# A change to a kernel

A Trainium2 kernel in raw Bass. Each change is traced through the code before it is run; then its result is given, and at the end why.

## The inputs

From the reference program:

~~~python
D_MODEL = 1024
BATCH = 1
SEQ = 512
DEPTH = 2
DEC_BATCH = 8
DEC_SEQ = 1
PAST_LEN = 2048
PAGE_SIZE = 128
MIX_HALF = D_MODEL // 2
SC_WIDTH = MIX_HALF
SC_K = 3
GLA_HEADS = 4
GLA_DV = MIX_HALF // GLA_HEADS
GLA_DK = GLA_DV // 2
GLA_RANK = 16
GLA_TAU = 16.0
GLA_CHUNK = 16
FOX_HEADS = 8
FOX_HD = MIX_HALF // FOX_HEADS
Q_BLOCK = 128
FOX_BIAS_LO = 3.0
FOX_BIAS_HI = 12.0
CF_WIDTH = MIX_HALF
CF_K = 31
D_FF = ((8 * D_MODEL + 3 * 256 - 1) // (3 * 256)) * 256
DN_ALPHA = (2 * DEPTH) ** 0.25
DN_BETA = (8 * DEPTH) ** -0.25
EPS = 1e-5
AB_SPLITS = (SC_WIDTH, SC_WIDTH, SC_WIDTH, GLA_HEADS * GLA_DK, GLA_HEADS * GLA_DK, GLA_HEADS * GLA_DV, GLA_HEADS * GLA_DV, GLA_RANK)
CD_SPLITS = (FOX_HEADS * FOX_HD, FOX_HEADS * FOX_HD, FOX_HEADS * FOX_HD, FOX_HEADS, CF_WIDTH, CF_WIDTH)
F32 = jnp.float32
kernel_name = 'hybrid_conv_gla_fox_conformer_step'
~~~

The reference program's inputs, by name, type and shape:

~~~text
x_prompt: float32 [1, 512, 1024]
x_sample: float32 [8, 1, 1024]
state_conv_a: float32 [8, 2, 512]
state_gla: float32 [8, 4, 64, 128]
cache_k: float32 [160, 128, 8, 64]
cache_v: float32 [160, 128, 8, 64]
cache_logf: float32 [160, 128, 8]
state_conv_d: float32 [8, 30, 512]
page_table: int32 [8, 16]
ab_w_in: float32 [1024, 3088]
ab_conv_w: float32 [3, 512]
gla_w_gate2: float32 [16, 256]
gla_b_gate: float32 [256]
gla_norm_g: float32 [128]
ab_w_out: float32 [1024, 1024]
cd_w_in: float32 [1024, 2568]
fox_b_f: float32 [8]
cf_conv_w: float32 [31, 512]
cf_conv_b: float32 [512]
cf_ln_g: float32 [512]
cf_ln_b: float32 [512]
cd_w_out: float32 [1024, 1024]
ffn_w_in: float32 [2, 1024, 5632]
ffn_w_out: float32 [2, 2816, 1024]
ln_g: float32 [2, 2, 1024]
ln_b: float32 [2, 2, 1024]
~~~

## The kernel

This version passes the check below. Parts that the changes do not touch are left out, as marked.

~~~python
from contextlib import ExitStack
import numpy as np
import concourse.bass as bass
from concourse import mybir
F32 = mybir.dt.float32
F32R = mybir.dt.float32r
BF16 = mybir.dt.bfloat16
I32 = mybir.dt.int32
ALU = mybir.AluOpType
ACT = mybir.ActivationFunctionType
AX = mybir.AxisListType.X
P = 128
D = 1024
KD = D // P
# ... lines 15 to 17 left out
HT = T // 2
# ... lines 19 to 24 left out
HALF_KF = KF // 2
# ... lines 26 to 31 stand in the diff
CLAMPED = "VectorE clamps the table to the cache's pages, and the sync engine waits for that"
# ... lines 33 to 42 left out
CD_GROUPS = (CD_Q, CD_GATE, CD_K, CD_GATE, CD_V)
# ... lines 44 to 59 stand in the diff
for _name, _w in _PARAMS:
    PARAM_AT[_name] = _n
    _n += _w
PARAM_COLS = _n
CONST_AT = {"ident": 0, "ones": 128, "later": 256, "scan": 384, "pick": 896, "causal": 904, "rows": 1032, "batch": 1040}
CONST_COLS = 904 + 128 + 8 + 4
IMASK_COLS = LEVELS * 64 + 128
def bass_hybrid_step(nc, A, O):
    with ExitStack() as ctx:
# ... lines 69 to 71 left out
        def sem(name):
            return ctx.enter_context(nc.semaphore(name))
# ... lines 74 to 92 left out
        par = keep("par", [P, PARAM_COLS])
        con = keep("con", [P, CONST_COLS])
        mean = at("mean", [P, T], small[0])
        imask = keep("imask", [P, IMASK_COLS], I32)
        table = keep("table", [1, NB * PAGES], I32)
        ident_b = keep("ident_b", [P, P], BF16)
        causal_b = keep("causal_b", [P, P], BF16)
        o_rstd = small[0]
        rstd = keep("rstd", [P, T])
# ... lines 102 to 111 left out
        tiny = keep("tiny", [P, 16])
# ... lines 113 to 120 left out
        ident = con[:, 0:128]
        ones = con[:, 128:256]
# ... lines 123 to 191 left out
        prob = at("prob", [P, 2, 2, 512], o_xs + 8192)
# ... lines 193 to 197 left out
        ps = ctx.enter_context(nc.psum_tensor("ps", [P, 8, 512], F32))
# ... lines 199 to 214 left out
        ln_part = sem("ln_part")
        ln_added = sem("ln_added")
        ln_middle = sem("ln_middle")
        ln_squared = sem("ln_squared")
# ... lines 219 to 222 left out
        ln_veps = sem("ln_veps")
# ... lines 224 to 229 stand in the diff
        cd_scaled, cd_done = sem("cd_scaled"), sem("cd_done")
# ... lines 231 to 256 left out
        s_ready, neg_max, exp_done, p_ready, p_turned, pt_copied, pv_done, o_evac = (
            sem(n) for n in ("s_ready", "neg_max", "exp_done", "p_ready", "p_turned", "pt_copied", "pv_done", "o_evac"))
# ... lines 259 to 267 left out
        m_part, m_rows, r_ready, past_copied, l_copied = (
            sem(n) for n in ("m_part", "m_rows", "r_ready", "past_copied", "l_copied"))
# ... lines 270 to 272 left out
        PH = {}
# ... lines 274 to 280 left out
        def halves(ap):
            return ap.rearrange("p (h n) -> p h n", h=2)
        @block.sync
        def _(sp):
# ... lines 285 to 333 left out
            def page_slots(first, behind):
                for u in range(first, behind):
# ... lines 336 to 338 left out
                    sp.wait_ge(pages_free, u + 1)
                    for g in range(4):
                        sp.dma_start(pages[:, u % 4, g, :], cache[bass.ds(of_batch[0][4 * (u % 4) + g], 1)].rearrange("o p n -> p (o n)"))\
# ... lines 342 to 348 stand in the diff
            beside = 4 * NB + 4 + sum(VALUES_BEHIND.values())
            page_slots(issued, beside)
            sp.wait_ge(slot_used, SPLIT + PH["cd_in"][0] + TILES_CD)
            sp.dma_start(conv_state[:], A["conv_d_state"]).then_inc(state_in, 16)
# ... lines 353 to 356 left out
            with sp.Fori(0, 11) as i:
                weights("f1_in", i)
# ... lines 359 to 365 stand in the diff
            sp.wait_ge(logf_sent, 16)
            sp.wait_ge(conv_sent, 16)
        @block.scalar
        def _(act):
# ... lines 370 to 422 left out
                m, at = (4 * i + j + 1) * tiles // slots - 1, PARAM_AT["ln_gb"] + 16 * LN_OF[idx]
# ... lines 424 to 470 left out
            def scaled_row(idx, k):
                at = PARAM_AT["ln_gb"] + 16 * LN_OF[idx] + 2 * k
                act.wait_ge(ln_scaled, LN_BASE[idx] + k + 1)
                nc.scalar.activation(x[:, k, :], x[:, k, :], ACT.Identity, bias=par[:, at + 1:at + 2],
                                     scale=par[:, at:at + 1]).then_inc(ln_out, 1)
# ... lines 476 to 486 left out
                product(name, lambda i, j: after_tile(2 * i + j // 2) if j % 2 == 1 else None, peeled=2)
# ... lines 488 to 497 stand in the diff
                    t = gate_0 if first else gate_t
                    at = 2 if first else 0
                    act.wait_ge(gate_scaled, m0 + m + 1)
                    nc.scalar.activation(t[:], t[:], ACT.Silu, bias=wgb[:, at, 1:2]).then_inc(gate_ready, 1)
                def hidden(m, first=False):
# ... lines 503 to 642 left out
            def forget_logits(h):
                act.wait_ge(f_sum, 2 * h + 2)
                nc.scalar.activation(frow[0][:, HT * h:HT * h + HT], ps[:, 4, 0:HT], ACT.Identity,
                                     bias=par_of("b_f", 1)).then_inc(f_read, 1)
# ... lines 647 to 649 left out
            def forget_gates():
                act.wait_ge(f_read, 4)
                link(nc.scalar.activation(frow[1][:], frow[0][:], ACT.Abs))
                link(nc.scalar.activation(frow[1][:], frow[1][:], ACT.Exp, scale=-1.0))
                link(nc.scalar.activation(frow[2][:], frow[1][:], ACT.Ln, bias=1.0))
                nc.scalar.activation(frow[3][:], frow[2][:], ACT.Exp, scale=-1.0).then_inc(f_log, 1)
            def shifted(i, j, done, func=ACT.Identity):
                act.wait_ge(cd_scaled, done + 1)
                dst = pj2[:, CD_GROUPS[i] + j, :]
                nc.scalar.activation(dst, dst, func, bias=wgb[:, 4 * i + j, 1:2]).then_inc(cd_done, 1)
            def gate_shifted(t):
                act.wait_ge(cd_scaled, 4 + 4 * (t // 2) + t + 1)
                dst = pj2[:, CD_GATE + t, :]
                nc.scalar.activation(dst, dst, ACT.Sigmoid, bias=wgb[:, GATE_TILES[t], 1:2]).then_inc(cd_done, 1)
            def score_rows_of(part):
                act.wait_ge(pages_free, 16 * part + 20)
                act.wait_ge(kt_done, part)
                nc.scalar.activation(score_rows[:], ps[:, 5 + 2 * part, :], ACT.Copy).then_inc(ks_copied, 1)
            def cached_exps(part):
                act.wait_ge(s_shifted, part + 1)
                nc.scalar.activation(s_all[:, 4 * part:4 * part + 4], s_all[:, 4 * part:4 * part + 4], ACT.Exp).then_inc(p_all, 1)
            def exps(n):
                w, b = P * (UNIT_TILES[n % 4] + 1), n % 2
                act.wait_ge(neg_max, n + 1)
                if n >= 2:
                    act.wait_ge(p_turned, n - 1)
                for h2 in range(2):
                    last = nc.scalar.activation(prob[:, b, h2, 0:w], ps[:, h2, 0:w], ACT.Exp, bias=tiny[:, 2 * b + h2:2 * b + h2 + 1],
                                                accum_out=tiny[:, 4 + 2 * b + h2:5 + 2 * b + h2])
                last.then_inc(exp_done, 1)
            def probabilities(n):
                w, b = P * (UNIT_TILES[n % 4] + 1), n % 2
                act.wait_ge(r_ready, n + 1)
                for h2 in range(2):
                    last = nc.scalar.activation(prob[:, b, h2, 0:w], prob[:, b, h2, 0:w], ACT.Copy,
                                                scale=tiny[:, 8 + 2 * b + h2:9 + 2 * b + h2])
                last.then_inc(p_ready, 1)
            def at_slot(i, j):
                if (i, j) == (4, 3):
                    exps(0)
                if i == 0:
# ... lines 691 to 694 left out
                    else:
# ... lines 696 to 702 stand in the diff
                elif i == 2:
# ... lines 704 to 712 stand in the diff
                    scaled_row(1, 2 * j + 1)
# ... lines 714 to 720 left out
            def value_tokens(c):
                act.wait_ge(v_turned, c + 2)
                nc.scalar.activation(vtok2[:, c, :], ps[:, (2, 3, 4, 2)[c], :], ACT.Copy).then_inc(v_tok, 1)
# ... lines 724 to 738 left out
            def conv_out():
                g, b = par_of("cf_g", 4), par_of("cf_lb", 4)
                for k in range(4):
                    act.wait_ge(cv_scaled, k + 1)
                    nc.scalar.activation(pj2[:, CD_GATE + k, :], pj2[:, CD_GATE + k, :], ACT.Silu,
                                         bias=b[:, k:k + 1], scale=g[:, k:k + 1]).then_inc(cv_out, 1)
# ... lines 745 to 747 left out
            def evacuate(pair):
                act.wait_ge(pv_done, 4 * pair + 4)
                nc.scalar.activation(pj2[:, CD_Q + pair, 0:TP], ps[:, 4, :], ACT.Copy).then_inc(o_evac, 1)
            for n in range(STEPS):
# ... lines 752 to 754 left out
# ... lines 755 to 761 stand in the diff
# ... lines 762 to 781 left out
        def _(pool):
# ... lines 783 to 914 left out
# ... lines 915 to 920 stand in the diff
            pe.sem_inc(pages_free, 4)
            def idle_products(count):
                for _ in range(count):
                    nc.tensor.matmul(ps[:, 7, 0:264], q_wide[:, 0, 0:P], q_wide[:].rearrange("p a n -> p (a n)")[:, 0:264], start=True, stop=True)
            pe.wait_ge(dve_own, 1)
            idle_products(5)
# ... lines 927 to 939 left out
            def product(name, split=None, idx=None, ln=None, rows=x_rows, order=range(KD), behind_tile=None, behind_body=None,
                        behind_slot=None, inside=None, within=None):
                s, slots, t, _ = PH[name]
                hi, lo = rows
                end = T if ln is None else TX
                def body(i, first_slots=False, behind=None, within=None):
                    for j in range(4):
# ... lines 947 to 955 left out
                        if name in BLOCKS:
                            par2, tile, first, lastk = j // 2, t // 2 + i, j % 2 == 0, j % 2 == 1
# ... lines 958 to 1020 left out
            def product_halves(name, split, rows, first, behind=None):
                s, _, t, _ = PH[name]
                hi, lo = rows
                for half in range(2):
                    for j in range(4):
                        pe.wait_ge(w_rest, s + 4 * half + j + 1)
                        for t2 in range(2):
# ... lines 1028 to 1030 left out
                            for k in range(4):
                                if j == 0 and t2 == 0:
                                    pe.wait_ge(x_split, split + 4 * half + k + 1)
                                mm = three(out, j % 2, 4 * (first ^ half) + k, 4 * t2 + k, hi, lo, k == 0, k == 3)
                            mm.then_inc(slot_used if t2 else half_done, 1)
                            if half == 0 and behind:
                                behind(2 * j + t2)
            def mean_sums(idx):
# ... lines 1039 to 1047 stand in the diff
                for r in range(2):
                    for h in range(2):
                        mm = nc.tensor.matmul(ps[:, 4 + h, 0:HT], ones, sq[:, r, HT * h:HT * h + HT], start=r == 0, stop=r == 1)
                mm.then_inc(ln_var, 1)
            def sums(idx):
                j, base = LN_OF[idx], LN_BASE[idx]
                pe.wait_ge(ln_part, j + 1)
# ... lines 1055 to 1258 left out
            def turn_scores(part):
                pe.wait_ge(ks_copied, part + 1)
                pe.wait_ge(s_ready_all, part)
                for s in range(4):
                    mm = nc.tensor.transpose(ps[:, 6, P * s:P * s + P], score_rows[:, P * s:P * s + P], ident)
                mm.then_inc(kt_done, 1)
            def scores(n):
                pair, tt = n // 4, UNIT_TILES[n % 4]
                w = P * (tt + 1)
                if n == 0:
                    pe.wait_ge(acc_free[0], PH["cd_in"][2] // 2 + 10 + 1)
                    pe.wait_ge(rows_ready, 1)
                    pe.wait_ge(cd_done, 12)
                else:
                    pe.wait_ge(exp_done, n)
                for h2 in range(2):
                    r0 = 64 * h2
                    nc.tensor.matmul(ps[:, h2, 0:w], pj2[r0:r0 + 64, CD_Q + pair, P * tt:P * tt + P],
                                     pj2[r0:r0 + 64, CD_K + pair, 0:w], start=True, stop=False)
                for h2 in range(2):
                    r0 = 64 * h2 + 32 * (pair % 2)
                    nc.tensor.matmul(ps[:, h2, 0:w], left_rows[r0:r0 + 32, P * tt:P * tt + P],
                                     right_rows[pair // 2][r0:r0 + 32, 0:w], start=False, stop=False)
                for h2 in range(2):
                    mm = nc.tensor.matmul(ps[:, h2, P * tt:w], ident_b[:], causal_b[:], start=False, stop=True)
# ... lines 1284 to 1294 stand in the diff
                for u in range(first, first + VALUES_BEHIND.get(m, 0)):
                    value_slot(u)
                if (i, j) == (1, 1):
                    pe.wait_ge(later_in, 1)
                    pe.wait_ge(ln_centered, LN_BASE[1] + KD)
                    for h in range(2):
# ... lines 1301 to 1303 left out
                        mm = nc.tensor.matmul(out, ones, lf_later[:, 8 * h:8 * h + 8, :].rearrange("p g n -> p (g n)"),
                                              start=False, stop=True)
                    mm.then_inc(later_sum, 1)
                if i == 2 and j % 2 == 0:
# ... lines 1308 to 1322 stand in the diff
                if s == 0:
                    if b == 1:
                        pe.wait_ge(decay_ready, 1)
                    elif b == 5:
                        turn_scores(0)
                    pe.wait_ge(q_staged, b + 1)
                first, last = b % 4 == 0, b % 4 == 3
                pe.wait_ge(page_in[s], 64 * b + 64)
                for pair in range(4):
                    for g in range(4):
                        mm = nc.tensor.matmul(ps[32 * g:32 * g + 32, 5 + 2 * (b // 4), P * s:P * s + P],
                                              q_wide[:, b % 2, 32 * pair:32 * pair + 32], pages[:, s, g, P * pair:P * pair + P],
                                              start=first and s == 0 and pair == 0, stop=last and s == 3 and pair == 3)
                mm.then_inc(pages_free, 1)
# ... lines 1337 to 1343 left out
            def maxima_cast(part, bank):
                pe.wait_ge(m_diag, part + 1)
                nc.tensor.matmul(ps[:, bank, 256:288], ones[0:32, :], small_b[0:32, 0:32], start=True, stop=True).then_inc(m_cast, 1)
# ... lines 1347 to 1351 left out
            def values_turned(c):
# ... lines 1353 to 1359 left out
                for h in range(4):
                    mm = nc.tensor.transpose(ps[:, (2, 3, 4, 2)[c], P * h:P * h + P], pj2[:, CD_V + h, P * c:P * c + P], ident)
                mm.then_inc(v_turned, 1)
            def turned(n):
                pe.wait_ge(p_ready, n + 1)
                if n == 0:
                    pe.wait_ge(v_tok, 5)
                else:
                    pe.wait_ge(pt_copied, n)
                for h2 in range(2):
                    for c in range(UNIT_TILES[n % 4] + 1):
                        mm = nc.tensor.transpose(ps[:, 2 + h2, P * c:P * c + P], prob[:, n % 2, h2, P * c:P * c + P], ident)
                mm.then_inc(p_turned, 1)
            def outputs(n):
                pair, tt = n // 4, UNIT_TILES[n % 4]
# ... lines 1375 to 1417 left out
            used = sum(VALUES_BEHIND.values())
            value_slot(used)
            for c in range(3):
                values_turned(c)
# ... lines 1422 to 1434 stand in the diff
                    value_slot(used)
# ... lines 1436 to 1453 left out
            def deviations_cast():
                pe.wait_ge(root_ready, 3)
                pe.wait_ge(acc_free[1], PH["f1_out"][2] // 2 + 3 + 2)
                for c, t, behind in ((0, 0, P), (1, P, 2 * P), (2, 2 * P, HT), (2, HT, 3 * P), (3, 3 * P, TP), (4, TP, T)):
                    row = t - min(P * c, T - P)
# ... lines 1459 to 1467 stand in the diff
            own = [0]
# ... lines 1469 to 1473 left out
            for free in (acc_free[0], acc_free[1], hid_ready):
                dve.sem_inc(free, 1)
# ... lines 1476 to 1485 left out
            def residual_and_center(name, idx):
                s, slots, t, tiles = PH[name]
                base = LN_BASE[idx]
                done = 0
                for m in range(tiles):
# ... lines 1491 to 1503 left out
                    if m >= 4:
                        first = done
# ... lines 1506 to 1510 left out
                        if m < 7:
                            dve.wait_ge(ln_centered, base + done)
                            if m == 4:
                                link(V.tensor_tensor(rstd[:], x[:, CENTERED[0], :], x[:, CENTERED[1], :], ALU.add))
                                first = 2
                            for i in range(first, done):
                                last = V.tensor_tensor(rstd[:], rstd[:], x[:, CENTERED[i], :], ALU.add)
# ... lines 1518 to 1521 left out
            def residual(name, idx):
# ... lines 1523 to 1525 left out
                for m in range(tiles):
                    dve.wait_ge(slot_used, SPLIT + s + (m + 1) * slots // tiles)
                    V.scalar_tensor_tensor(out=halves(x[:, m, :]), in0=halves(x[:, m, :]), scalar=ALPHA, in1=acc(m),
                                           op0=ALU.mult, op1=ALU.add).then_inc(acc_free[m % 2], 1)
# ... lines 1530 to 1537 stand in the diff
                                        xh[:, :, T:TX].bitcast(F32), ALU.subtract).then_inc(gb_split, 1)
# ... lines 1539 to 1544 stand in the diff
                if m % 2:
# ... lines 1546 to 1552 left out
            def second_halves(name, idx):
                s, _, t, _ = PH[name]
                at = PARAM_AT["ln_gb"] + 16 * LN_OF[idx]
                hi = {0: 2, 1: 3, 3: 5}[idx] * KD
                for m in range(KD):
                    of_half(name, 1, m)
                    dve.wait_ge(acc_free[m % 2], (t + KD + m) // 2 + 1)
                    V.tensor_tensor(halves(x[:, m, :]), halves(x[:, m, :]), acc(m), ALU.add).then_inc(acc_free[m % 2], 1)
# ... lines 1561 to 1568 stand in the diff
                                        xh[:, :, T:TX].bitcast(F32), ALU.subtract).then_inc(gb_split, 1)
# ... lines 1570 to 1575 stand in the diff
            def center(idx, ks):
                for k in ks:
                    V.scalar_tensor_tensor(out=halves(x[:, k, :]), in0=ps[:, 6:8, 0:HT], scalar=-1.0 / D,
                                           in1=halves(x[:, k, :]), op0=ALU.mult, op1=ALU.add).then_inc(ln_centered, 1)
            def add_squares(idx):
                dve.wait_ge(ln_sq, LN_BASE[idx] + KD)
                link(V.tensor_tensor(sq[:, 0:4, :], sq[:, 0:4, :], sq[:, 4:8, :], ALU.add))
                V.tensor_tensor(sq[:, 0:2, :], sq[:, 0:2, :], sq[:, 2:4, :], ALU.add).then_inc(ln_sq_added, 1)
            def inverse_deviation(idx):
                dve.wait_ge(ln_std, LN_OF[idx] + 1)
# ... lines 1586 to 1588 left out
            def mean_taken(dst, j, at, copied, count):
                V.tensor_copy(wgb[:, at, :], ps[:, 2 * j + 1, HT:HT + 2]).then_inc(wgb_ready, 1)
                dve.wait_ge(wgb_ready, copied)
                V.scalar_tensor_tensor(out=halves(dst), in0=halves(mean[:]), scalar=wgb[:, at, 0:1], in1=acc(j),
                                       op0=ALU.mult, op1=ALU.subtract).then_inc(acc_free[j], 1)
                dve.wait_ge(acc_free[j], count)
            def scaled(dst):
                return V.scalar_tensor_tensor(out=dst, in0=dst, scalar=-1.0, in1=rstd[:], op0=ALU.mult, op1=ALU.mult)
            def normalise_last(idx):
                base = LN_BASE[idx]
                dve.wait_ge(ln_squared, 1)
# ... lines 1600 to 1618 stand in the diff
                    dve.wait_ge(x_hi, lo + k + 1)
                    V.tensor_tensor(xl[:, k, 0:T], src(k), xh[:, k, 0:T].bitcast(F32), ALU.subtract).then_inc(x_split, 1)
            def x_rows(k):
                return x[:, k, :]
            def hidden(name, idx):
                s, _, t, _ = PH[name]
# ... lines 1625 to 1770 left out
            def sample_keys(part):
                dve.wait_ge(vb_sum, part + 1)
                for b in range(4 * part, 4 * part + 4):
                    for h2 in range(2):
                        r = slice(64 * h2, 64 * h2 + 64)
                        last = V.tensor_tensor(gla_kv[r, b], ps[r, 4 + b % 4, 0:256].rearrange("p (a v) -> p a v", a=2),
# ... lines 1777 to 1838 left out
            def chunk_state(c):
# ... lines 1840 to 1842 left out
                for hp in range(2):
                    for h2 in range(2):
# ... lines 1845 to 1848 left out
                        else:
                            last = V.scalar_tensor_tensor(out=gla_s[r, c, hp, :], in0=gla_s[r, c - 1, hp, :],
# ... lines 1851 to 1905 left out
            def taken(m):
                dve.wait_ge(slot_used, m + (SPLIT + PH["cd_in"][0] + 1))
                V.tensor_copy(wgb[:, m, :], ps[:, 2 * (m % 2) + 1, HT:HT + 2]).then_inc(wgb_ready, 1)
                dve.wait_ge(wgb_ready, m + (44 + 1))
                if m < 4:
                    V.tensor_scalar(wgb[:, m, 1:2], wgb[:, m, 1:2], 64 ** -0.5, None, ALU.mult)
                V.scalar_tensor_tensor(out=halves(tile_of(m)), in0=halves(mean[:]), scalar=wgb[:, m, 0:1], in1=acc(m),
                                       op0=ALU.mult, op1=ALU.subtract).then_inc(acc_free[m % 2], 1)
            def of_rows(m):
                dst = tile_of(m)
                dve.wait_ge(acc_free[m % 2], m // 2 + (CD0 + 2))
                ins = V.scalar_tensor_tensor(out=dst, in0=dst, scalar=-(64 ** -0.5) if m < 4 else -1.0, in1=rstd[:],
                                             op0=ALU.mult, op1=ALU.mult)
                if m // 4 in (1, 3) and m % 2:
                    link(ins)
                else:
                    ins.then_inc(cd_scaled, 1)
# ... lines 1923 to 1933 left out
            for g in range(PAGES - 3, -1, -1):
# ... lines 1935 to 1944 stand in the diff
                last = V.tensor_copy(qblk[r, :, :, h2], pj2[r, CD_Q:CD_Q + 4, TP:T])
            link(last)
            def stage_query(b):
# ... lines 1948 to 1952 left out
                at_ = 8 * (b % 4)
                V.tensor_copy(wide[:, :, at_:at_ + 2], qblk[:, :, b:b + 1, :].rearrange("p a o c -> p a (o c)")).then_inc(q_staged, 1)
# ... lines 1955 to 1957 left out
            def forget_gates(part):
# ... lines 1959 to 2009 left out
            def taps(count, tiles):
                for _ in range(count):
                    left = [t for t in range(tiles) if tapped[t] < CF_TAPS]
                    if not left:
                        return
                    t = min(left, key=lambda t: (tap_of[t], t))
                    j = tapped[t]
                    out = pj2[:, CD_GATE + t, 0:TP]
                    if j == 0:
                        ins = V.tensor_scalar(out, upad[:, t, 0:TP], wd[:, t, 0:1], par_of("cf_b", 4)[:, t:t + 1], ALU.mult, ALU.add)
                    else:
                        dve.wait_ge(d_tap, tap_of[t])
                        ins = V.scalar_tensor_tensor(out=out, in0=upad[:, t, j:j + TP], scalar=wd[:, t, j:j + 1], in1=out,
                                                     op0=ALU.mult, op1=ALU.add)
                    ins.then_inc(d_tap, 1)
                    taps_issued[0] += 1
                    tapped[t], tap_of[t] = j + 1, taps_issued[0]
# ... lines 2027 to 2030 left out
            def maxima_diagonal(part, bank):
                dve.wait_ge(m_rows, part + 1)
                link(V.tensor_reduce(small_c[0:32, 0:1], ps[0:32, bank, P:2 * P], AX, ALU.max))
                V.tensor_scalar(small_b[0:32, 0:32], ident[0:32, 0:32], small_c[0:32, 0:1], None, ALU.mult).then_inc(m_diag, 1)
            def shift(part, bank):
                dve.wait_ge(m_cast, part + 1)
                rows = sa[:, 32 * part:32 * part + 32]
                V.tensor_tensor(rows, rows, ps[:, bank, 256:288][:, :, None].to_broadcast([P, 32, PAGES + 1]), ALU.subtract)\
                    .then_inc(s_shifted, 1)
            def stage_p(b):
                if b >= 2:
                    dve.wait_ge(pages_free, 4 * b + 32)
                    past_at = 8 * ((b - 2) % 4)
                    V.memset(p_blocks[:, b % 2, :, past_at:past_at + 8], 0.0)
                at_ = 8 * (b % 4)
                V.tensor_copy(p_blocks[:, b % 2, :, at_:at_ + 8],
                              s_all[:, b:b + 1, :, 0:PAGES].rearrange("p o h g -> p g (o h)")).then_inc(p_staged, 1)
            def weight_rest(m):
# ... lines 2049 to 2051 left out
                dve.wait_ge(w_rounded, n + 1)
                V.tensor_tensor(wl[:, slot % SPLIT, 0:KD * P], raw[:, slot, 0:KD * P], wh[:, slot % SPLIT, 0:KD * P].bitcast(F32),
                                ALU.subtract).then_inc(w_rest, 1)
            def unit_max(n):
                dve.wait_ge(s_ready, n + 1)
                V.tensor_reduce(tiny[:, n % 2 * 2:n % 2 * 2 + 2], ps[:, 0:2, 0:P * (UNIT_TILES[n % 4] + 1)], AX, ALU.max, negate=True).then_inc(neg_max, 1)
            def inverse_sum(n):
                b = n % 2 * 2
                dve.wait_ge(exp_done, n + 1)
                V.reciprocal(tiny[:, 8 + b:10 + b], tiny[:, 4 + b:6 + b]).then_inc(r_ready, 1)
            for i in range(1, 5):
                for j in range(4):
                    taken(4 * i + j)
                    of_rows(4 * i + j)
# ... lines 2066 to 2073 left out
                    if (i, j) == (1, 1):
                        dve.wait_ge(later_sum, 1)
                        V.tensor_copy(decay[:].rearrange("p b h g -> p g (b h)"),
                                      ps[:, 6:8, :].rearrange("p k (g n) -> p (k g) n", g=8)).then_inc(decay_ready, 1)
# ... lines 2078 to 2114 stand in the diff
                    dve.wait_ge(pv_all, part)
# ... lines 2116 to 2131 left out
            def conv_center(h):
                dve.wait_ge(cv_mean, h + 1)
                for k in range(4):
                    row = pj2[:, CD_GATE + k, cols(h)]
                    last = V.scalar_tensor_tensor(out=row, in0=ps[:, 6 - h, 0:HT], scalar=-1.0 / 512, in1=row, op0=ALU.mult, op1=ALU.add)
# ... lines 2137 to 2140 left out
            def sample_outputs():
# ... lines 2142 to 2144 left out
                for h2 in range(2):
# ... lines 2146 to 2150 left out
                    link(V.tensor_tensor(acc_o, of(self_p[r, :]), pj2[r, CD_V:CD_V + 4, TP:T], ALU.mult))
                    link(V.tensor_tensor(acc_o, acc_o, cached, ALU.add))
# ... lines 2153 to 2165 stand in the diff
                if n == 9:
# ... lines 2167 to 2169 left out
                if n in STAGED_IN:
                    if STAGED_IN[n] == 4:
                        dve.wait_ge(p_all, 2)
                    stage_p(STAGED_IN[n])
                if n == 13:
                    mask_values(1)
                elif n == 14:
                    sample_outputs()
                taps(min(3, STEP_TAPS[n]), 4)
                if n < STEPS - 1:
                    inverse_sum(n + 1)
                taps(max(0, STEP_TAPS[n] - 3), 4)
                if n in (CONV_AT + 1, CONV_AT + 2):
                    conv_center(n - CONV_AT - 1)
            assert tapped == [CF_TAPS] * 4
            dve.wait_ge(o_evac, 4)
            for k in range(4):
                dve.wait_ge(x_hi, 4 * KD + 1 + k)
                V.tensor_tensor(fox_lo[:, k, :], pj2[:, CD_Q + k, :], fox_hi[:, k, :].bitcast(F32), ALU.subtract).then_inc(x_split, 1)
# ... lines 2189 to 2208 left out
LN_BASE = [0, 8, None, 16, 24]
LN_OF = [0, 1, None, 2, 3]
# ... lines 2211 to 2283 left out
    par = np.zeros((P, PARAM_COLS), np.float32)
# ... lines 2285 to 2336 left out
~~~

## The check

Each version is built for the chip and then run in the instruction-level simulator with its race detector on. The run must end, and the outputs must be finite and agree with the reference within bounds. A version can fail by a data race, a semaphore race, a deadlock, NaN or inf, wrong values, a read of memory that it has not written, or a refusal by the build. The simulator fills memory that was never written with NaN and refuses most reads of bytes that still belong to an earlier tile. The race detector takes semaphore waits and drains, with what follows from them, as order. Queue order serves between TensorE's matmuls and transposes, except in the row-tile case below; on another engine it does not order a compute instruction's write after an earlier compute instruction's read, whatever the distance. It also counts as data races, when nothing orders them, two engines on one PSUM bank and 32-partition quadrant, reads included; two matmuls from different row tiles of one tiling mode into one bank and quadrant; and two Pool instructions in which different Q7 cores both read or both write the same 16 partitions, the cores being counted from each operand's start partition. A wait on an engine's compute instruction covers its earlier compute instructions. Most reads of SBUF or PSUM bytes last written under another tensor's name are refused, padding included.

## Change 1, to the kernel above

~~~diff
--- before.py
+++ after.py
@@ -26,6 +26,8 @@
 ALPHA = float(4 ** 0.25)
 EPS = 1e-5
 GUESS = 3
+POOL_CENTERED = (5, 6, 7)
+POOL_OUT = (2, 5)
 CENTERED = (3, 4, 0, 5, 1, 6, 2, 7)
 CENTERED_AT = {4: (0, 1, 2), 5: (3, 4), 6: (5, 6), 7: (7,)}
 NEG = -1e30
@@ -44,16 +46,17 @@
 GATE_TILES = (4, 6, 12, 14)
 TILES_GATED = {1: (0, 1, 1, 2), 2: (2, 2, 2, 2), 3: (2, 3, 3, 4), 4: (4, 4, 4, 4)}
 STEPS = 16
-TAPS_BESIDE = {(1, 2): 5, (1, 3): 3, (2, 0): 7, (2, 1): 7, (2, 2): 7, (2, 3): 7, (3, 0): 3, (3, 1): 1, (3, 2): 1, (3, 3): 3, (4, 0): 6, (4, 1): 7, (4, 2): 4, (4, 3): 3}
+TAPS_BESIDE = {(1, 2): 5, (1, 3): 3, (2, 0): 7, (2, 1): 7, (2, 2): 7, (2, 3): 7, (3, 0): 3, (3, 1): 2, (3, 2): 4, (3, 3): 4, (4, 0): 1, (4, 1): 7, (4, 2): 4, (4, 3): 3}
 STEP_TAPS = (5, 5, 5, 4, 5, 5, 4, 5, 4, 5, 4, 5, 4, 0, 0, 0)
 CONV_AT = 13
 UNIT_TILES = (3, 0, 2, 1)
-KEYS_BEHIND = {5: 4, 6: 2, 7: 3, 8: 2, 9: 3, 10: 2, 11: 3, 12: 2, 13: 3, 14: 2, 15: 3, 16: 3}
-VALUES_BEHIND = {17: 2, 18: 3, 19: 3}
+KEYS_WITHIN = 4
+KEYS_BEHIND = {5: 1, 6: 3, 7: 3, 8: 2, 9: 3, 10: 3, 11: 2, 12: 3, 13: 3, 14: 2, 15: 3}
+VALUES_BEHIND = {16: 3, 17: 3, 18: 2, 19: 3}
 VALUES_AHEAD = 2
-STEP_VALUES = (1, 2, 1, 3, 1, 2, 1, 3, 1, 2, 1, 3, 1, 0, 0, 0)
-QUERY_BESIDE = {6: 2, 8: 3, 10: 4, 11: 5, 13: 6, 14: 7}
-STAGED_IN = {0: 3, 2: 4, 4: 5, 6: 6, 8: 7}
+STEP_VALUES = (1, 1, 1, 3, 1, 1, 1, 3, 1, 1, 1, 3, 1, 0, 0, 0)
+QUERY_BESIDE = {6: 2, 7: 3, 9: 4, 10: 5, 12: 6, 13: 7}
+STAGED_IN = {2: 4, 4: 5, 6: 6, 8: 7}
 _PARAMS = [("ln_gb", 64), ("conv_a", 12), ("conv_d", 124), ("cf_b", 4), ("cf_g", 4), ("cf_lb", 4),
            ("b_gate", 2), ("norm_g", 1), ("b_f", 1), ("w_r", 256), ("w_gate2", 256)]
 PARAM_AT, _n = {}, 0
@@ -224,6 +227,7 @@
         ln_std = sem("ln_std")
         ln_scaled = sem("ln_scaled")
         ln_out = sem("ln_out")
+        ln_pool = sem("ln_pool")
         ln_sq_added = sem("ln_sq_added")
         gb_hi, gb_split = sem("gb_hi"), sem("gb_split")
         gate_scaled, up_scaled, wgb_ready = sem("gate_scaled"), sem("up_scaled"), sem("wgb_ready")
@@ -342,7 +346,7 @@
                           .then_inc(page_in[u % 4], 16)
             of_batch, issued = [None], 0
             for m in range(TILES_CD - 8 + SPLIT):
-                count = 2 if m < 4 else KEYS_BEHIND[m + 2]
+                count = 3 if m == 3 else 2 if m < 4 else KEYS_BEHIND[m + 2]
                 page_slots(issued, issued + count)
                 issued += count
                 weight_slot("cd_in" if m < TILES_CD - 8 else "cd_out", 2 + m // 4 if m < TILES_CD - 8 else 0, m % 4)
@@ -359,7 +363,10 @@
             with sp.Fori(0, 4) as i:
                 weights("f1_out", i)
             for first, behind in ((0, 2), (2, 4), (4, 6), (6, 7), (7, 8)):
-                sp.wait_ge(ln_out, 3 * KD + behind)
+                by_pool = sum(k < behind for k in POOL_OUT)
+                sp.wait_ge(ln_out, 3 * KD + behind - by_pool)
+                if by_pool:
+                    sp.wait_ge(ln_pool, len(POOL_CENTERED) + by_pool)
                 sp.dma_start(O["y"][:, first:behind, :], x[:, first:behind, :]).then_inc(y_sent, 16)
             sp.wait_ge(y_sent, 80)
             sp.wait_ge(out_sent, 16 * OUT_CD)
@@ -488,10 +495,12 @@
             def normalise_last(idx):
                 act.wait_ge(ln_sum, LN_OF[idx] + 1)
                 nc.scalar.activation(halves(rstd[:]), ps[:, 6:8, 0:HT], ACT.Square).then_inc(ln_squared, 1)
+                nc.scalar.activation(halves(mean[:]), ps[:, 6:8, 0:HT], ACT.Copy, scale=1.0 / D).then_inc(ln_squared, 1)
                 act.wait_ge(token_sum, 3)
                 nc.scalar.activation(small_c[:, 0:5], ps[:, 4, 0:5], ACT.Sqrt, bias=eps_c[:, 0:1], scale=1.0 / D).then_inc(ln_std, 1)
                 for k in range(KD):
-                    scaled_row(idx, k)
+                    if k not in POOL_OUT:
+                        scaled_row(idx, k)
             def gated(name, idx):
                 m0 = 0 if name == "f0_in" else 22
                 def gate(m, first=False):
@@ -696,7 +705,7 @@
                         for t in range(4):
                             shifted(0, t, t)
                     return
-                if (i, j) == (4, 1):
+                if (i, j) == (4, 0):
                     score_rows_of(1)
                 if i in (1, 3) and j % 2 == 0:
                     gate_shifted(i - 1 + j // 2)
@@ -704,9 +713,9 @@
                     shifted(2, j, 6 + j)
                 elif i == 4:
                     shifted(4, j, 12 + j)
-                if (i, j) == (2, 3):
+                if (i, j) == (2, 2):
                     score_rows_of(0)
-                if (i, j) == (4, 0):
+                if (i, j) == (3, 3):
                     cached_exps(0)
                 if i == 1:
                     scaled_row(1, 2 * j)
@@ -755,7 +764,7 @@
                 if n < STEPS - 1:
                     exps(n + 1)
                     probabilities(n + 1)
-                if n == 1:
+                if n == 0:
                     cached_exps(1)
                 if n in (CONV_AT + 1, CONV_AT + 2):
                     conv_squares(n - CONV_AT - 1)
@@ -915,6 +924,14 @@
             pool.wait_ge(out_sent, 16 * OUT_CD)
             product("f1_in", hidden("f1_in"))
             squares_added("f1_out", 4)
+            pool.wait_ge(ln_squared, 2)
+            for k in POOL_CENTERED:
+                nc.gpsimd.tensor_tensor(x[:, k, :], x[:, k, :], mean[:], ALU.subtract).then_inc(ln_pool, 1)
+            for k in POOL_OUT:
+                at_ = PARAM_AT["ln_gb"] + 16 * LN_OF[4] + 2 * k
+                pool.wait_ge(ln_scaled, LN_BASE[4] + k + 1)
+                nc.gpsimd.tensor_scalar(x[:, k, :], x[:, k, :], par[:, at_:at_ + 1], par[:, at_ + 1:at_ + 2], ALU.mult, ALU.add)\
+                    .then_inc(ln_pool, 1)
         @block.tensor
         def _(pe):
             pe.sem_inc(slot_used, SPLIT)
@@ -1039,9 +1056,7 @@
                 j = LN_OF[idx]
                 pe.wait_ge(ln_part, j + 1)
                 for h in range(2):
-                    nc.tensor.matmul(ps[:, 6 + h, 0:HT], ones, rstd[:, HT * h:HT * h + HT], start=True, stop=False)
-                for h in range(2):
-                    mm = nc.tensor.matmul(ps[:, 6 + h, 0:HT], ones, x[:, KD - 1, HT * h:HT * h + HT], start=False, stop=True)
+                    mm = nc.tensor.matmul(ps[:, 6 + h, 0:HT], ones, rstd[:, HT * h:HT * h + HT], start=True, stop=True)
                 mm.then_inc(ln_sum, 1)
             def square_sums(idx):
                 pe.wait_ge(ln_sq_added, LN_OF[idx] + 1)
@@ -1284,11 +1299,9 @@
                 mm.then_inc(s_ready, 1)
             def key_slots(i, j):
                 m = 4 * i + j
-                if m == 5:
-                    pe.wait_ge(ln_std, 2)
-                elif m == 15:
+                if m == 14:
                     self_scores()
-                first = sum(KEYS_BEHIND.get(t, 0) for t in range(m))
+                first = KEYS_WITHIN + sum(KEYS_BEHIND.get(t, 0) for t in range(m))
                 for u in range(first, first + KEYS_BEHIND.get(m, 0)):
                     key_slot(u)
                 first = sum(VALUES_BEHIND.get(t, 0) for t in range(m))
@@ -1308,15 +1321,20 @@
                     forget_logits(j // 2)
                 elif i == 2:
                     forget_parts_added(j // 2)
-                if m == 16:
+                if m == 15:
                     maxima_cast(0, 4)
+                elif m == 17:
+                    turn_scores(1)
                 elif m == 18:
-                    turn_scores(1)
                     scores(0)
                 elif m == 19:
                     maxima_turned(1, 6)
             def within_tile(i, j):
-                if (i, j) == (4, 0):
+                if (i, j) == (1, 1):
+                    pe.wait_ge(ln_std, 2)
+                    for u in range(KEYS_WITHIN):
+                        key_slot(u)
+                elif (i, j) == (3, 3):
                     maxima_turned(0, 4)
             def key_slot(u):
                 b, s = u // 4, u % 4
@@ -1422,13 +1440,12 @@
             for u in range(used + 1, used + VALUES_AHEAD):
                 value_slot(u)
             values_turned(3)
+            maxima_cast(1, 6)
             used += VALUES_AHEAD
             for n in range(STEPS):
                 if n < STEPS - 1:
                     scores(n + 1)
-                if n == 0:
-                    maxima_cast(1, 6)
-                elif n == 5:
+                if n == 5:
                     cached_sums()
                 turned(n)
                 for _ in range(STEP_VALUES[n]):
@@ -1459,9 +1476,14 @@
                     mm = nc.tensor.matmul(ps[:, 2 + t // HT, t % HT:t % HT + behind - t], small_c[:, 8 + c:9 + c].to_broadcast([P, P]),
                                           ident[:, row:row + behind - t], start=True, stop=True)
                 mm.then_inc(root_cast, 1)
+            def idle_products(count):
+                for _ in range(count):
+                    nc.tensor.matmul(ps[:, 5, 0:P], ones, ident, start=True, stop=True)
             product("f1_out", idx=4)
             sums(4)
+            idle_products(4)
             deviations_by_token()
+            idle_products(2)
             deviations_cast()
         @block.vector
         def _(dve):
@@ -1530,8 +1552,6 @@
                     if 0 < m < KD - 1:
                         dve.wait_ge(acc_free[m % 2], (t + m) // 2 + 2)
                         link(V.tensor_tensor(rstd[:], x[:, 0, :] if m == 1 else rstd[:], x[:, m, :], ALU.add))
-                        if m == KD - 2:
-                            dve.sem_inc(ln_part, 1)
                     if m == 0:
                         dve.wait_ge(gb_hi, LN_OF[idx] + 1)
                         V.tensor_tensor(xl[:, :, T:TX], par[:, at:at + 16].rearrange("p (k c) -> p k c", c=2),
@@ -1539,6 +1559,7 @@
                     dve.wait_ge(x_hi, hi + m + 1)
                     V.scalar_tensor_tensor(out=xl[:, m, 0:T], in0=x[:, m, :], scalar=par[:, at + 2 * m:at + 2 * m + 1],
                                            in1=xh[:, m, 0:T].bitcast(F32), op0=ALU.mult, op1=ALU.subtract).then_inc(x_split, 1)
+                V.tensor_tensor(rstd[:], rstd[:], x[:, KD - 1, :], ALU.add).then_inc(ln_part, 1)
             def of_half(name, half, m):
                 s, _, t, _ = PH[name]
                 n = KD * half + m
@@ -1561,8 +1582,6 @@
                     if 0 < m < KD - 1:
                         dve.wait_ge(acc_free[m % 2], (t + KD + m) // 2 + 2)
                         link(V.tensor_tensor(rstd[:], x[:, 0, :] if m == 1 else rstd[:], x[:, m, :], ALU.add))
-                        if m == KD - 2:
-                            dve.sem_inc(ln_part, 1)
                     if m == 0:
                         dve.wait_ge(gb_hi, LN_OF[idx] + 1)
                         V.tensor_tensor(xl[:, :, T:TX], par[:, at:at + 16].rearrange("p (k c) -> p k c", c=2),
@@ -1570,6 +1589,7 @@
                     dve.wait_ge(x_hi, hi + m + 1)
                     V.scalar_tensor_tensor(out=xl[:, m, 0:T], in0=x[:, m, :], scalar=par[:, at + 2 * m:at + 2 * m + 1],
                                            in1=xh[:, m, 0:T].bitcast(F32), op0=ALU.mult, op1=ALU.subtract).then_inc(x_split, 1)
+                V.tensor_tensor(rstd[:], rstd[:], x[:, KD - 1, :], ALU.add).then_inc(ln_part, 1)
             def mean_of_rows(idx):
                 dve.wait_ge(ln_sum, LN_OF[idx] + 1)
                 link(V.tensor_scalar(halves(mean[:]), ps[:, 6:8, 0:HT], 1.0 / D, None, ALU.mult))
@@ -1600,19 +1620,23 @@
                 def center(k):
                     return V.scalar_tensor_tensor(out=halves(x[:, k, :]), in0=ps[:, 6:8, 0:HT], scalar=-1.0 / D,
                                                   in1=halves(x[:, k, :]), op0=ALU.mult, op1=ALU.add).then_inc(ln_middle, 1)
-                center(0)
                 dve.wait_ge(ln_var, LN_OF[idx] + 1)
                 V.scalar_tensor_tensor(out=halves(rstd[:]), in0=halves(rstd[:]), scalar=-1.0 / D, in1=ps[:, 0:2, 0:HT],
                                        op0=ALU.mult, op1=ALU.add).then_inc(ln_veps, 1)
-                for k in range(1, 5):
+                dve.wait_ge(ln_squared, 2)
+                center(0)
+                for k in range(1, 3):
                     center(k)
                 dve.wait_ge(ln_std, LN_OF[idx] + 1)
                 V.reciprocal(small_c[:, 8:13], small_c[:, 0:5]).then_inc(root_ready, 1)
-                for k in range(5, KD):
+                for k in range(3, KD - len(POOL_CENTERED)):
                     center(k)
                 dve.wait_ge(root_cast, 5)
                 for k in range(KD):
-                    dve.wait_ge(ln_middle, k + 1)
+                    if k in POOL_CENTERED:
+                        dve.wait_ge(ln_pool, k - POOL_CENTERED[0] + 1)
+                    else:
+                        dve.wait_ge(ln_middle, k + 1)
                     V.tensor_tensor(halves(x[:, k, :]), halves(x[:, k, :]), ps[:, 2:4, 0:HT], ALU.mult).then_inc(ln_scaled, 1)
             def rest_rows(src, lo):
                 for k in range(KD):
@@ -1935,10 +1959,9 @@
                 link(V.tensor_tensor(lf_later[:, g, :], lf_later[:, g + 1, :], lfp[:, g + 1, :], ALU.add))
             dve.sem_inc(later_in, 1)
             inverse_deviation(1)
-            for m in range(3):
+            taken(3)
+            for m in range(4):
                 of_rows(m)
-            taken(3)
-            of_rows(3)
             dve.wait_ge(cd_done, 4)
             for h2 in range(2):
                 r = slice(64 * h2, 64 * h2 + 64)
@@ -2078,37 +2101,41 @@
                         dve.wait_ge(decay_ready, 1)
                         V.memset(s_all[:, :, :, PAGES], NEG)
                         link(V.memset(p_blocks[:], 0.0))
-                    if (i, j) == (3, 2):
+                    if (i, j) == (3, 0):
                         add_decay(0)
                     if 4 * i + j in QUERY_BESIDE:
                         stage_query(QUERY_BESIDE[4 * i + j])
-                    if i == 3 and j < 3:
+                    if i == 3 and j < 2:
                         forget_gates(j)
-                    if (i, j) == (3, 3):
+                    elif (i, j) == (4, 0):
+                        forget_gates(2)
+                    if (i, j) == (3, 2):
                         dve.wait_ge(self_sum, 1)
                         link(V.tensor_copy(s_all[0:1, :, :, PAGES].rearrange("p b (a c) -> p b a c", a=4),
                                            ps[0:1, 4, 0:64].rearrange("p (a b c) -> p b a c", a=4, b=NB)))
                         maxima(0)
-                    elif (i, j) == (4, 0):
+                    elif (i, j) == (3, 3):
                         shift(0, 4)
-                        taps(TAPS_BESIDE[4, 0] // 2, 4)
+                        taps(TAPS_BESIDE[3, 3] // 2, 4)
                         dve.wait_ge(p_all, 1)
                         for b in range(2):
                             stage_p(b)
-                    done = TAPS_BESIDE[4, 0] // 2 if (i, j) == (4, 0) else 0
+                    done = TAPS_BESIDE[3, 3] // 2 if (i, j) == (3, 3) else 0
                     taps(TAPS_BESIDE.get((i, j), 0) - done, TILES_GATED[i][j])
-                    if (i, j) == (3, 3):
+                    if (i, j) == (3, 2):
                         maxima_diagonal(0, 4)
                     if (i, j) == (3, 0):
                         dve.wait_ge(cd_done, 10)
                         V.tensor_tensor(small_a[:].rearrange("p (a b c) -> p a b c", a=4, b=NB), qblk[:],
                                         pj2[:, CD_K:CD_K + 4, TP:T][:, :, :, None].to_broadcast([P, 4, NB, 2]), ALU.mult).then_inc(self_in, 1)
                     if (i, j) == (4, 2):
+                        stage_p(2)
                         unit_max(0)
-                    elif (i, j) == (4, 3):
-                        stage_p(2)
                         add_decay(1)
                         maxima(1)
+                    elif (i, j) == (4, 3):
+                        maxima_diagonal(1, 6)
+                        stage_p(3)
             def mask_values(part):
                 dve.wait_ge(pages_free, 52 + 16 * part)
                 if part > 0:
@@ -2153,13 +2180,11 @@
                     last = V.tensor_tensor(pj2[r, CD_Q:CD_Q + 4, TP:T], acc_o, of(small_d[r, :]), ALU.mult)
                 last.then_inc(y_cd, 1)
             inverse_sum(0)
-            maxima_diagonal(1, 6)
+            shift(1, 6)
             for n in range(STEPS):
                 if n < STEPS - 1:
                     unit_max(n + 1)
-                if n == 0:
-                    shift(1, 6)
-                elif n == 4:
+                if n == 4:
                     cached_parts()
                 elif n == 6:
                     cached_inverse()
~~~

### Trace

1. The diff, in order.
- Constants: `POOL_CENTERED`, `POOL_OUT`, tap, key, value, query and staging schedules, new `KEYS_WITHIN = 4`.
- New semaphore `ln_pool`.
- Sync: page count 3 at m=3; the output waits are split between `ln_out` and `ln_pool`.
- ScalarE: `normalise_last` also writes `mean` from banks 6-7 and skips `POOL_OUT` rows; `score_rows_of` and `cached_exps` move earlier.
- Pool: centers x tiles 5-7, scales and shifts tiles 2 and 5.
- TensorE: `mean_sums` uses `rstd` alone; `key_slots` and `within_tile` are reordered; `maxima_cast` moves; a second `idle_products` writes bank 5.
- VectorE: the last add into `rstd` carries `ln_part`; centering is split; cd work is rescheduled.

2. Schedule totals. Keys: 4 + (1+3+3+2+3+3+2+3+3+2+3 = 28) = 32 = 4·NB with NB = 8. Values: 3+3+2+3 = 11, plus `VALUES_AHEAD` 2, plus 19 in `STEP_VALUES`, gives 32. The totals agree.

3. Sync's lookup `KEYS_BEHIND[m + 2]`: does key 16, now removed, get asked for? The loop runs to `TILES_CD - 8 + SPLIT`. `TILES_CD` is 20 by the VectorE loop over tiles 0-19, and the two split weight buffers indexed by `j % 2` against `slot % SPLIT` suggest SPLIT = 2. Then m ends at 13 and the last key is 15, which exists.

4. Do the page loads and the weights wait on each other in a circle? Issued pages after m = 2, 3, 4, 13 are 6, 9, 12, 36. `sp.wait_ge(pages_free, u + 1)` with four free slots at the start needs 2, 5, 8 and 32 keys consumed. TensorE has consumed 4 inside tile 5, 5 behind tile 5, 8 behind tile 6 and 32 behind tile 15. Weight slot m feeds tile 8+m (for m = 12 and 13, the first slots of `cd_out`, behind all cd tiles), later than each of those points, so sync alone makes no cycle here.

5. Within tile (1,1): `pe.wait_ge(ln_std, 2)`, then keys 0-3. Each has b = 0. Key 0 has s = 0 and waits `q_staged` 1; no `decay_ready` wait applies at b = 0.

6. Behind tile (1,1): m = 5, and `first = KEYS_WITHIN + sum(KEYS_BEHIND.get(t, 0) for t in range(m))` = 4 + 0. `KEYS_BEHIND[5]` is 1, so the loop calls `key_slot(4)`. Then `b, s = u // 4, u % 4` gives b = 1, s = 0. The code says `if s == 0:` / `if b == 1:` / `pe.wait_ge(decay_ready, 1)`. Who supplies that increment?

7. The increment is on VectorE: at `(i, j) == (1, 1)` it does `dve.wait_ge(later_sum, 1)` and then copies `decay` with `.then_inc(decay_ready, 1)`. `later_sum` comes from `mm.then_inc(later_sum, 1)` in `key_slots`, under `if (i, j) == (1, 1)`, below the key loop and the value loop. TensorE's stream is therefore: keys 0-3, wait `decay_ready` 1, key 4, then the later sums. VectorE cannot pass `later_sum` before the instruction behind TensorE's own wait.

8. Could an earlier increment break the circle? The other printed VectorE use, `dve.wait_ge(decay_ready, 1)`, is a wait. The printed lines hold one producer of `later_sum` and one of `decay_ready`. Formerly tile 5 took keys 0-3, all b = 0, and key 4 came behind tile 6, after the later sums. Moving four keys ahead and leaving one at tile 5 pulls key 4 in front of them. Each engine runs its own program and meets the others through semaphores, as the Trainium skill's architecture overview states, so TensorE does not skip past the wait. The cycle stands.

9. The remaining places, briefly. `mean_sums`: the VectorE add reads `x[:, KD - 1, :]` after `dve.wait_ge(x_hi, hi + m + 1)` for m = 7, the same wait that already guards the preceding reader of that row; `rstd` was linked at m = 6. The sum now has all eight tiles, and later centering waits for `ln_sum`, which covers this read.

10. Final norm. ScalarE writes `mean`, `ln_squared` reaches 2, and Pool and VectorE's `center(0)` both wait for 2, so ScalarE's read of banks 6-7 ends before VectorE's centering reads there. VectorE's `rstd` step in front of that wait touches banks 0-1. Pool's operands are all SBUF, which the PSUM rules of the Trainium skill require, since GpSimd cannot reach PSUM.

11. Counts there. Pool raises `ln_pool` to 3, then 4 and 5. VectorE waits 1, 2, 3 for tiles 5, 6, 7 and `ln_middle` 1-5 for tiles 0-4. ScalarE outputs 0, 1, 3, 4, 6, 7; sync waits `ln_out` 26, 27, 28, 29, 30 and `ln_pool` 4, 5, 5, 5. These match the tiles sent. Whether some engine other than ScalarE squares x tiles 5-7 lies in left-out lines.

12. `idle_products` is redefined in the TensorE function after its first call; Python rebinding leaves the early five products on bank 7. The new ones write bank 5, while the printed last-norm readers use banks 0-1, 2-3, 4 and 6-7. Nothing printed there reads bank 5.

13. Weighing: the circle of step 7 holds on every schedule. TensorE should stop at `decay_ready` before key 4 while VectorE stops at `later_sum`. It is met in the cd projection, before the reworked attention steps and the final norm, so the forecast is a deadlock.

Verdict before the run: it deadlocks (chance of passing: 3 in 100).

### Result

The version deadlocked.

~~~text
DeadlockException: Deadlock detected!
simulate(): machine quiescent with 12 timeline(s) still parked — deadlock:
  Core 0: PE waits for DVE, DVE waits for PE.
  The program has branches, so an instruction said to be still to come may never run.
  Core 0: PE is stuck at I-7385 (EventSemaphore, just before kernel.py:1351): decay_ready (Sem204) is 0 and must be >= 1. DVE I-11411 (TensorCopy, kernel.py:2099) would add 1, but DVE is stuck at it.
  Core 0: DVE is stuck at I-11411 (TensorCopy, kernel.py:2099): later_sum (Sem203) is 0 and must be >= 1. PE I-7407 (Matmult, kernel.py:1317) would add 1, but comes 21 instructions after I-7385, where PE is stuck.
  Core 0: SP is stuck at I-12477 (FusedRegOps, just before kernel.py:345): pages_free (Sem228) is 8 and must be >= 9. PE I-7401 (Matmult, kernel.py:1351) would add 1, but comes 16 instructions after I
~~~

## Trying a fix

Steps 6 to 8 found it: PE stuck on `decay_ready` 0 is key 4's wait, DVE stuck on `later_sum` 0 is the `decay` copy. SP's `pages_free` 8, needing 9, follows. The repair issues tile 5's keys behind the later sums, keeping every schedule count.

~~~diff
--- before.py
+++ after.py
@@ -1302,7 +1302,4 @@
                 if m == 14:
                     self_scores()
-                first = KEYS_WITHIN + sum(KEYS_BEHIND.get(t, 0) for t in range(m))
-                for u in range(first, first + KEYS_BEHIND.get(m, 0)):
-                    key_slot(u)
                 first = sum(VALUES_BEHIND.get(t, 0) for t in range(m))
                 for u in range(first, first + VALUES_BEHIND.get(m, 0)):
@@ -1318,4 +1315,7 @@
                                               start=False, stop=True)
                     mm.then_inc(later_sum, 1)
+                first = KEYS_WITHIN + sum(KEYS_BEHIND.get(t, 0) for t in range(m))
+                for u in range(first, first + KEYS_BEHIND.get(m, 0)):
+                    key_slot(u)
                 if i == 2 and j % 2 == 0:
                     forget_logits(j // 2)
~~~

TensorE now raises `later_sum` before key 4 waits, so VectorE can copy `decay` and raise `decay_ready`. Keys and values never share a tile, so their order stays, and no page count moves. Key 4 writes bank 5, apart from banks 6 and 7 of the sums. It also needs `q_staged` 2, likely raised in left-out lines before tile 6. The main risk is a second fault hidden later, in the reworked attention steps or final norm. Chance of passing: 76 in 100.

The patched version passed the check.

The passing run confirms that with the later sums ahead of key 4 both waits are met, and the check found no second fault behind them; the patched version was not run on a chip. The patch cures the fault. It changes the place of key 4 alone, and key 4's own wait on `decay_ready` already required the `decay` copy first. Counting key 4 to tile 6 in `KEYS_BEHIND` is another place to mend, not run. That `q_staged` 2 comes before tile 6 was a guess at left-out lines.

## Why change 1 failed

A wait can be met only if its producer does not depend on work that stands behind it in the same engine's stream. The rule follows from in-order engine programs that meet through semaphores. Before the change tile 5 took only keys of b = 0, so the first key with a `decay_ready` wait came behind the sums.

A chip would hang too: the Trainium skill's page on hangs lists an unsatisfiable set of semaphore waits as a cause (not run).

The trace in hindsight. Steps 6 to 8 decided it, and the message names the same two semaphores. Step 4's page counts recount to 6, 9, 12 and 36. Step 3 took SPLIT = 2 and 20 tiles from indirect signs, and step 11 left the squaring of tiles 5-7 to unseen lines. The first run stopped in the cd projection and tested nothing of the final norm. The patched version keeps the norm changes of steps 9 to 12 and passed, so their reading held as far as the check goes. The trace named no second fault, and none showed.

To carry over. When a schedule change moves numbered work units to an earlier slot, recompute which unit now meets each conditional wait, and check that the wait's producer does not depend on work issued later on the same engine.
